# MoE routing: the one-hot gather and gate matrices built on VectorE in place of GpSimd

A Trainium2 kernel in raw Bass, reviewed for correctness before it was run.

## The reference

~~~python
import jax, jax.numpy as jnp
from jax import lax
import numpy as np
D_MODEL = 1024
BATCH = 1
SEQ = 256
DEPTH = 2
N_MIXERS = 2
N_A_LAYERS = (DEPTH + 1) // 2
N_B_LAYERS = DEPTH // 2
RMS_EPS = 1e-6
RWKV_HEAD = 64
RWKV_HEADS = D_MODEL // RWKV_HEAD
LORA_DECAY = 64
LORA_AAA = 64
LORA_GATE = 160
RWKV_GN_EPS = 64e-5
N_SHIFT = 6
RET_HEADS = 4
RET_QK = D_MODEL // RET_HEADS
RET_V = 2 * RET_QK
RET_CHUNK = 128
ROPE_BASE = 10000.0
D_FF = 2816
N_EXPERTS = 8
TOP_K = 2
D_FF_EXPERT = 3584
kernel_name = "hybrid_rwkv7_retnet_moe"
def rmsnorm(x, g):
    xf = x.astype(jnp.float32)
    y = xf * lax.rsqrt(jnp.mean(xf * xf, axis=-1, keepdims=True) + RMS_EPS)
    return (y * g.astype(jnp.float32)).astype(x.dtype)
def token_shift(x):
    return jnp.pad(x, ((0, 0), (1, 0), (0, 0)))[:, :-1]
def rwkv7_time_mix(h, mu, wr, wk, wv, wo, w0, w1, w2, a0, a1, a2, g1, g2,
                   k_k, k_a, r_k, gn_w, gn_b):
    B, T, D = h.shape
    H, N = RWKV_HEADS, RWKV_HEAD
    f32 = jnp.float32
    dx = token_shift(h) - h
    xr = h + dx * mu[0]
    xw = h + dx * mu[1]
    xk = h + dx * mu[2]
    xv = h + dx * mu[3]
    xa = h + dx * mu[4]
    xg = h + dx * mu[5]
    r = xr @ wr
    k = xk @ wk
    v = xv @ wv
    w = -jax.nn.softplus(-(w0 + jnp.tanh(xw @ w1) @ w2)) - 0.5
    a = jax.nn.sigmoid(a0 + (xa @ a1) @ a2)
    g = jax.nn.sigmoid(xg @ g1) @ g2
    kk = (k * k_k).reshape(B, T, H, N).astype(f32)
    kk = kk / jnp.maximum(jnp.sqrt(jnp.sum(kk * kk, axis=-1, keepdims=True)), 1e-12)
    k = k * (1.0 + (a - 1.0) * k_a)
    def heads_tm(t):
        return t.astype(f32).reshape(B, T, H, N).transpose(1, 0, 2, 3)
    decay = jnp.exp(-jnp.exp(w.astype(f32)))
    a_h = heads_tm(a)
    kk_t = kk.transpose(1, 0, 2, 3)
    xs = (heads_tm(r), heads_tm(decay), heads_tm(k), heads_tm(v), -kk_t, kk_t * a_h)
    def step(S, inp):
        r_t, d_t, k_t, v_t, aa_t, bb_t = inp
        sa = jnp.einsum('bhvk,bhk->bhv', S, aa_t)
        S = S * d_t[:, :, None, :] + sa[..., :, None] * bb_t[..., None, :] \
            + v_t[..., :, None] * k_t[..., None, :]
        y = jnp.einsum('bhvk,bhk->bhv', S, r_t)
        return S, y
    S0 = jnp.zeros((B, H, N, N), f32)
    _, y = lax.scan(step, S0, xs)
    y = y.transpose(1, 0, 2, 3)
    mean = jnp.mean(y, axis=-1, keepdims=True)
    var = jnp.mean(jnp.square(y - mean), axis=-1, keepdims=True)
    y = ((y - mean) * lax.rsqrt(var + RWKV_GN_EPS)).reshape(B, T, D)
    y = y * gn_w.astype(f32) + gn_b.astype(f32)
    rh = r.astype(f32).reshape(B, T, H, N)
    kh = k.astype(f32).reshape(B, T, H, N)
    vh = v.astype(f32).reshape(B, T, H, N)
    bonus = jnp.sum(rh * kh * r_k.astype(f32), axis=-1, keepdims=True) * vh
    y = y + bonus.reshape(B, T, D)
    return ((y.astype(h.dtype) * g) @ wo).astype(h.dtype)
def rotate_every_two(t):
    t1 = t[..., ::2]
    t2 = t[..., 1::2]
    return jnp.stack((-t2, t1), axis=-1).reshape(t.shape)
def retention_rotation(t):
    T = t.shape[1]
    angle = 1.0 / (ROPE_BASE ** jnp.linspace(0.0, 1.0, RET_QK // 2, dtype=jnp.float32))
    angle = jnp.repeat(angle, 2)
    pos = jnp.arange(T, dtype=jnp.float32)
    ang = pos[:, None] * angle[None, :]
    sin = jnp.sin(ang)[None, :, None, :]
    cos = jnp.cos(ang)[None, :, None, :]
    return t * cos + rotate_every_two(t) * sin
def retention_mix(h, wq, wk, wv, wg, wo):
    B, T, D = h.shape
    H, dk, dv, C = RET_HEADS, RET_QK, RET_V, RET_CHUNK
    NC = T // C
    f32 = jnp.float32
    q = (h @ wq).astype(f32).reshape(B, T, H, dk)
    k = (h @ wk).astype(f32).reshape(B, T, H, dk) * (dk ** -0.5)
    v = (h @ wv).astype(f32).reshape(B, T, H, dv)
    g = h @ wg
    q = retention_rotation(q)
    k = retention_rotation(k)
    lg = jnp.log(1.0 - 2.0 ** (-5.0 - jnp.arange(H, dtype=f32)))
    n = jnp.arange(C, dtype=f32)
    diff = n[:, None] - n[None, :]
    intra = jnp.where(diff >= 0, jnp.exp(lg[:, None, None] * jnp.maximum(diff, 0.0)), 0.0)
    q_decay = jnp.exp(lg[:, None] * (n[None, :] + 1.0))
    k_decay = jnp.exp(lg[:, None] * (C - 1.0 - n[None, :]))
    chunk_decay = jnp.exp(lg * C)
    def chunks(t):
        return t.reshape(B, NC, C, H, t.shape[-1]).transpose(1, 0, 3, 2, 4)
    def step(R, inp):
        qc, kc, vc = inp
        s = jnp.einsum('bhcd,bhmd->bhcm', qc, kc) * intra[None]
        o = jnp.einsum('bhcm,bhme->bhce', s, vc) \
            + jnp.einsum('bhcd,bhde->bhce', qc, R) * q_decay[None, :, :, None]
        R = R * chunk_decay[None, :, None, None] \
            + jnp.einsum('bhmd,bhme->bhde', kc * k_decay[None, :, :, None], vc)
        return R, o
    R0 = jnp.zeros((B, H, dk, dv), f32)
    _, o = lax.scan(step, R0, (chunks(q), chunks(k), chunks(v)))
    o = o.transpose(1, 0, 3, 2, 4).reshape(B, T, H, dv)
    o = o * lax.rsqrt(jnp.mean(o * o, axis=-1, keepdims=True) + RMS_EPS)
    o = o.reshape(B, T, H * dv).astype(h.dtype)
    return ((jax.nn.silu(g) * o) @ wo).astype(h.dtype)
def swiglu(x, w1, w3, w2):
    return (jax.nn.silu(x @ w1) * (x @ w3)) @ w2
def moe_swiglu(h, router, w1, w3, w2):
    B, T, D = h.shape
    xt = h.reshape(B * T, D)
    logits = (xt @ router).astype(jnp.float32)
    top_val, top_idx = lax.top_k(logits, TOP_K)
    gates = jax.nn.softmax(top_val, axis=-1)
    combine = jnp.sum(jax.nn.one_hot(top_idx, N_EXPERTS, dtype=jnp.float32) * gates[..., None], axis=1)
    out = jnp.zeros((B * T, D), jnp.float32)
    for e in range(N_EXPERTS):
        out = out + combine[:, e:e + 1] * swiglu(xt, w1[e], w3[e], w2[e]).astype(jnp.float32)
    return out.astype(h.dtype).reshape(B, T, D)
def setup_inputs(seed: int = 0) -> dict:
    key = jax.random.key(seed)
    ks = iter(jax.random.split(key, 48))
    D = D_MODEL
    NA, NB = N_A_LAYERS, N_B_LAYERS
    H, N = RWKV_HEADS, RWKV_HEAD
    def nrm(shape, scale):
        return jax.random.normal(next(ks), shape, jnp.float32) * scale
    def uni(shape, lo, hi):
        return jax.random.uniform(next(ks), shape, jnp.float32, lo, hi)
    inp = {}
    inp["x"] = nrm((BATCH, SEQ, D), 1.0)
    inp["norm_mix"] = 1.0 + nrm((DEPTH, D), 0.02)
    inp["norm_ffn"] = 1.0 + nrm((DEPTH, D), 0.02)
    inp["norm_final"] = 1.0 + nrm((D,), 0.02)
    inp["a_mu"] = uni((NA, N_SHIFT, D), 0.0, 1.0)
    inp["a_wr"] = nrm((NA, D, D), D ** -0.5)
    inp["a_wk"] = nrm((NA, D, D), D ** -0.5)
    inp["a_wv"] = nrm((NA, D, D), D ** -0.5)
    inp["a_wo"] = nrm((NA, D, D), D ** -0.5)
    inp["a_w0"] = uni((NA, D), -6.0, 1.0)
    inp["a_w1"] = nrm((NA, D, LORA_DECAY), D ** -0.5)
    inp["a_w2"] = nrm((NA, LORA_DECAY, D), 0.1 * LORA_DECAY ** -0.5)
    inp["a_a0"] = nrm((NA, D), 0.1)
    inp["a_a1"] = nrm((NA, D, LORA_AAA), D ** -0.5)
    inp["a_a2"] = nrm((NA, LORA_AAA, D), 0.1 * LORA_AAA ** -0.5)
    inp["a_g1"] = nrm((NA, D, LORA_GATE), D ** -0.5)
    inp["a_g2"] = nrm((NA, LORA_GATE, D), LORA_GATE ** -0.5)
    inp["a_kk"] = 0.85 + nrm((NA, D), 0.05)
    inp["a_ka"] = 1.0 + nrm((NA, D), 0.05)
    inp["a_rk"] = nrm((NA, H, N), 0.1)
    inp["a_gn_w"] = 1.0 + nrm((NA, D), 0.02)
    inp["a_gn_b"] = nrm((NA, D), 0.02)
    inp["b_wq"] = nrm((NB, D, RET_HEADS * RET_QK), D ** -0.5)
    inp["b_wk"] = nrm((NB, D, RET_HEADS * RET_QK), D ** -0.5)
    inp["b_wv"] = nrm((NB, D, RET_HEADS * RET_V), D ** -0.5)
    inp["b_wg"] = nrm((NB, D, RET_HEADS * RET_V), D ** -0.5)
    inp["b_wo"] = nrm((NB, RET_HEADS * RET_V, D), (RET_HEADS * RET_V) ** -0.5)
    inp["f_w1"] = nrm((NA, D, D_FF), D ** -0.5)
    inp["f_w3"] = nrm((NA, D, D_FF), D ** -0.5)
    inp["f_w2"] = nrm((NA, D_FF, D), D_FF ** -0.5)
    inp["m_router"] = nrm((NB, D, N_EXPERTS), D ** -0.5)
    inp["m_w1"] = nrm((NB, N_EXPERTS, D, D_FF_EXPERT), D ** -0.5)
    inp["m_w3"] = nrm((NB, N_EXPERTS, D, D_FF_EXPERT), D ** -0.5)
    inp["m_w2"] = nrm((NB, N_EXPERTS, D_FF_EXPERT, D), D_FF_EXPERT ** -0.5)
    return inp
def reference(x, norm_mix, norm_ffn, norm_final,
              a_mu, a_wr, a_wk, a_wv, a_wo, a_w0, a_w1, a_w2, a_a0, a_a1, a_a2,
              a_g1, a_g2, a_kk, a_ka, a_rk, a_gn_w, a_gn_b,
              b_wq, b_wk, b_wv, b_wg, b_wo,
              f_w1, f_w3, f_w2,
              m_router, m_w1, m_w3, m_w2):
    h = x
    for i in range(DEPTH):
        j = i // N_MIXERS
        u = rmsnorm(h, norm_mix[i])
        if i % N_MIXERS == 0:
            h = h + rwkv7_time_mix(u, a_mu[j], a_wr[j], a_wk[j], a_wv[j], a_wo[j],
                                   a_w0[j], a_w1[j], a_w2[j], a_a0[j], a_a1[j], a_a2[j],
                                   a_g1[j], a_g2[j], a_kk[j], a_ka[j], a_rk[j],
                                   a_gn_w[j], a_gn_b[j])
        else:
            h = h + retention_mix(u, b_wq[j], b_wk[j], b_wv[j], b_wg[j], b_wo[j])
        u = rmsnorm(h, norm_ffn[i])
        c = i // 2
        if i % 2 == 0:
            h = h + swiglu(u, f_w1[c], f_w3[c], f_w2[c]).astype(h.dtype)
        else:
            h = h + moe_swiglu(u, m_router[c], m_w1[c], m_w3[c], m_w2[c])
    return rmsnorm(h, norm_final)
_drawn_inputs = setup_inputs
def setup_inputs(seed=0):
    import zlib
    import numpy as np
    out = dict(_drawn_inputs(seed))
    spreads = {}
    factors = {'norm_final': 2.992, 'a_w1': 4.64, 'a_w2': 4.962}
    for name, (base, spread) in spreads.items():
        noise = np.random.default_rng([zlib.crc32(name.encode()), seed]).standard_normal(out[name].shape)
        drawn = base * np.exp(spread * noise) if base else spread * noise
        out[name] = __import__('jax').numpy.asarray(drawn.astype(out[name].dtype))
    for name, factor in factors.items():
        out[name] = (out[name] * factor).astype(out[name].dtype)
    return out
~~~

## The kernel before

This version passed the check below.

Parts that the change does not touch are left out, as marked.

~~~python
import math
from contextlib import ExitStack
import numpy as np
import concourse.bass as bass
from concourse import mybir
F32 = mybir.dt.float32
F32R = mybir.dt.float32r
I32 = mybir.dt.int32
ALU = mybir.AluOpType
ACT = mybir.ActivationFunctionType
AX = mybir.AxisListType
P = 128
D = 1024
T = 256
KT = D // P
TT = T // P
EPS = 1e-6
GN_EPS = 64e-5
NH, HN = 16, 64
NP = NH // 2
CH = 64
NC = T // CH
LEVELS = 6
FF = 2816
FT = FF // P
RH, RK, RV = 4, 256, 512
NE = 8
FE = 3584
FJ = FE // 512
SLOT = 4096
R_SLOTS = 10
UNIT = 2048
RING = 6
PAIRS, M_PAIRS = 3, 6
U_W2 = FT
U_Q = U_W2 + FT // 2
U_K = U_Q + RH
U_V = U_K + RH
U_G = U_V + 8
U_O = U_G + 8
PRE = U_O + 8
E_UNITS = 6 * FJ
FIRST = 4
EXTRA = 3
NI = NE + EXTRA
assert E_UNITS % RING == 0 and E_UNITS % M_PAIRS == 0
C_ID, C_ONE, C_TRI, C_IOTA, C_TIE, C_EIDX = 0, 128, 256, 384, 512, 576
C_COLS = 592
(V_NM0, V_NF0, V_NM1, V_NF1, V_MU, V_W0, V_A0, V_KK, V_KA, V_RK) = (0, 1, 2, 3, 4, 10, 11, 12, 13, 14)
P_ROUTER = 15 * KT
P_COLS = P_ROUTER + KT * NE
Q_BO, Q_MASK, Q_SEL, Q_ML, Q_MU, Q_EYE, Q_LEV = 0, 128, 256, 258, 322, 386, 450
Q_COLS = Q_LEV + 2 * LEVELS * 64
def const_tables():
# ... lines 55 to 58 left out
    c[:, C_TRI:C_TRI + P] = i[:, None] <= i[None, :]
    c[:, C_IOTA:C_IOTA + P] = i[None, :] + 1
    e = np.arange(NE)
    c[:, C_TIE:C_TIE + 64] = (e[None, :] < e[:, None]).reshape(-1)
# ... lines 63 to 85 left out
    for h in range(RH):
        lg = math.log(1.0 - 2.0 ** (-5.0 - h))
        for m0, c0, n, at in ((0, 0, 256, 0), (128, 128, 128, 256)):
            dif = (c0 + np.arange(n))[None, :] - (m0 + i)[:, None]
            tab[:, 2 * T + 384 * h + at:2 * T + 384 * h + at + n] = np.where(
                dif >= 0, np.exp(lg * np.maximum(dif, 0)) * RK ** -0.5, 0)
    return c, q, tab
def build(nc, x, consts, qconsts, tabs, params, rows, rstream, pstream, mstream, out):
    ctx = ExitStack()
    with ctx:
        def sb(name, cols, dt=F32):
            return ctx.enter_context(nc.sbuf_tensor(name, [P, cols], dt))
        def sem(name):
            return ctx.enter_context(nc.semaphore(name))
        PAIR_COLS, WORK = PAIRS * 2 * UNIT, 25088
        with nc.sbuf_tensor("mem", [P, RING * UNIT + PAIR_COLS + WORK], F32) as mem:
# ... lines 102 to 104 left out
        with nc.sbuf_tensor("work", [P, WORK], F32) as work:
            pass
        workr = sb("workr", WORK, F32R)
        h = sb("h", TT * D)
        cst = sb("cst", C_COLS)
        par = sb("par", P_COLS)
        small = sb("small", 256)
        route = sb("route", 384)
        itab = sb("itab", 8, I32)
        ps = ctx.enter_context(nc.psum_tensor("ps", [P, 8, 512], F32))
        def slot(p):
# ... lines 116 to 119 left out
        def pair(i):
            n = i % (M_PAIRS if i >= PRE else PAIRS)
            base, at = (pairs_r, n * 2 * UNIT) if n < PAIRS else (workr, 12288 + (n - PAIRS) * 2 * UNIT)
            return base[:, at:at + UNIT], base[:, at + UNIT:at + 2 * UNIT]
        def vec(v, k):
            return par[:, v * KT + k:v * KT + k + 1]
        hv = h[:, :].rearrange("p (t d) -> p t d", t=TT)
        ident = cst[:, C_ID:C_ID + P]
        ones = cst[:, C_ONE:C_ONE + P]
        def blk(n, count=1):
            return mem[:, 3 * SLOT + n * 2048:3 * SLOT + (n + count) * 2048]
# ... lines 131 to 137 left out
        BK = blk(0, 2).rearrange("p (n c x t) -> p n c x t", n=NP, c=NC, x=2)
        BKT = blk(2, 2).rearrange("p (n c k) -> p n c k", n=NP, c=NC)
        BKh = blk(8, 2).rearrange("p (n c k) -> p n c k", n=NP, c=NC)
        UV = blk(12, 2).rearrange("p (c h v) -> p c h v", c=NC, h=NH)
        gtok = blk(14).rearrange("p (t d) -> p t d", t=TT)
        vtok_r = blk(15).rearrange("p (t d) -> p t d", t=TT)
        AR = blk(16, 2).rearrange("p (n c x t) -> p n c x t", n=NP, c=NC, x=2)
# ... lines 145 to 147 left out
        for a, b, c in ((6, 7, 11), (8, 9, 10)):
            bd = [v.rearrange("p (x n s) -> p x n s", x=2, n=NP) for v in (blk(a), blk(b))]
            st = blk(c).rearrange("p (x n s) -> p x n s", x=4, n=NP)
            sets.append(dict(bdM=bd[0][:, 0], bdMT=bd[0][:, 1], bdT=bd[1][:, 0], bdTT=bd[1][:, 1],
                             T=st[:, 0], TT=st[:, 1], W=st[:, 2], WT=st[:, 3], bds=(blk(a), blk(b))))
# ... lines 153 to 161 left out
        lor, sg1, sg2 = lora_sb[:, 0:T], lora_sb[:, T:2 * T], lora_sb[0:32, 2 * T:3 * T]
        gC = small[:, 64:96]
        bon = small[:, 96:128].rearrange("p (t h) -> p t h", t=TT)
        gsum = small[:, 128:144]
        gvar = small[:, 144:160]
        gsd = small[:, 160:176]
        ss = small[:, 0:16]
        sd = small[:, 16:32]
        rstd = small[:, 32:48]
        def wk(a, n, dims="", base=work, **sizes):
            v = base[:, a:a + n]
# ... lines 173 to 185 left out
        ST = wk(20480, 1536, "h c", h=RH)
        rot = wk(0, 1024, "y x t", y=2, x=2)
        osq = wk(1024, 512)
        rss = small[:, 48:56]
        rsd = small[:, 56:64]
        rrs = small[:, 176:184]
        uT3 = wk(2048, 2048, "k t", k=KT)
        s1 = wk(2048, 1024, "b f", b=2)
        act = wk(3072, 1024, "b f", b=2)
        gfin = wk(4096, 1024)
        xeTh, xeTl = (wk(a, 1024, "k s", workr, k=KT) for a in (5120, 6144))
        oh = wk(7168, 256, "t s", t=TT)
        ohg = wk(7424, 256, "t s", t=TT)
        ohT = wk(7680, 256)
        actTh, actTl = (wk(a, 1024, "b g s", workr, b=2, g=4) for a in (8192, 9216))
        ysb = wk(10240, 1024)
        junk = wk(11264, 1024)
        rw = lambda a, n: route[:, a:a + n]
        s_x = sem("x_loaded")
        s_c = sem("tables_loaded")
# ... lines 206 to 267 left out
        s_de = sem("gate_exp_ready")
        s_tabr = sem("routing_ready")
        s_key = sem("places_and_gates_copied")
        s_oh = sem("one_hot_ready")
        s_xg = sem("tokens_gathered")
        s_xh = sem("gathered_high_parts_ready")
        s_xl = sem("gathered_low_parts_ready")
        s_gp = sem("moe_small_bank_ready")
        s_gd = sem("moe_small_stored")
        s_ga = sem("moe_act_high_parts_ready")
# ... lines 278 to 340 left out
        SMALL = 5 + FJ
        N_OT, N_ACT = 5, 6
        BACK = (7, 6, 5, 4)
        block = ctx.enter_context(nc.Block())
        @block.sync
        def _(sp):
# ... lines 347 to 351 left out
                if i == R_SLOTS - 1:
                    sp.wait_ge(s_ygT, 4)
                sp.dma_start(slot(i % 2), rstream[i]).then_inc(s_ra[i % 2], 16)
            for i in range(RING):
                if i in (2, 4):
                    sp.wait_ge(s_acc, i)
                sp.dma_start(unit(i), pstream[i]).then_inc(s_w[i % RING], 16)
            peeled = (PRE - RING) % RING
            for i in range(RING, RING + peeled):
                sp.wait_ge(s_lo, i - RING + 1)
                sp.dma_start(unit(i), pstream[i]).then_inc(s_w[i % RING], 16)
            with sp.Fori(0, (PRE - RING - peeled) // RING) as g:
                for j in range(RING):
                    i = RING + peeled + j
                    sp.wait_ge(s_lo, g * RING + (i - RING + 1))
                    sp.dma_start(unit(i), pstream[bass.ds(g * RING + i, 1), :, :].rearrange(
                        "a p n -> p (a n)")).then_inc(s_w[i % RING], 16)
            with sp.Fori(0, NE * E_UNITS // RING) as g:
                for j in range(RING):
                    i = PRE + j
                    sp.wait_ge(s_lo, g * RING + (i - RING + 1))
                    sp.dma_start(unit(i), mstream[bass.ds(g * RING + j, 1), :, :].rearrange(
                        "a p n -> p (a n)")).then_inc(s_w[i % RING], 16)
            sp.wait_ge(s_tabr, 1)
            extras = sp.value_load(itab[0:1, 0:1], min_val=0, max_val=EXTRA)
            for n in range(EXTRA):
                with sp.If(extras > n):
                    e = sp.value_load(itab[0:1, n + 1:n + 2], min_val=0, max_val=NE - 1)
                    base = PRE + (NE + n) * E_UNITS
                    with sp.Fori(0, E_UNITS // RING) as g:
                        for j in range(RING):
                            i = base + j
                            sp.wait_ge(s_lo, g * RING + (i - RING + 1))
                            sp.dma_start(unit(i), mstream[bass.ds(e * E_UNITS + g * RING + j, 1), :, :]
                                         .rearrange("a p n -> p (a n)")).then_inc(s_w[i % RING], 16)
                with sp.Else():
                    sp.nop()
            sp.wait_ge(s_fin, TT)
            sp.dma_start(out, xn_).then_inc(s_out, 16)
            sp.wait_ge(s_out, 16)
        @block.gpsimd
        def _(pool):
            chain = [0]
            def link(ins):
                chain[0] += 1
                ins.then_inc(p_step, 1)
                pool.wait_ge(p_step, chain[0])
            nc.gpsimd.memset(blk(12, 2), 0.0).then_inc(s_pz, 1)
            pool.wait_ge(s_nt, 4)
            nc.gpsimd.memset(d1T, 0.0).then_inc(s_pz, 1)
            pool.wait_ge(s_pe, J_V + 4)
            pool.wait_ge(s_pz, 2)
            for c in range(NC):
                r0 = 64 * (c % 2)
                nc.gpsimd.tensor_copy(UV[r0:r0 + 64, c], vtok_r[r0:r0 + 64, c // 2, :].rearrange(
                    "p (h v) -> p h v", h=NH)).then_inc(s_uv, 1)
                pool.wait_ge(s_uv, c + 1)
            pool.wait_ge(s_BK, 4)
            pool.wait_ge(s_AR, 3)
            nc.gpsimd.memset(sets[0]["bds"][0], 0.0).then_inc(s_zset, 1)
            nc.gpsimd.memset(sets[0]["bds"][1], 0.0).then_inc(s_zset, 1)
            pool.wait_ge(s_job, 8)
            nc.gpsimd.memset(sets[1]["bds"][0], 0.0).then_inc(s_zset, 1)
            nc.gpsimd.memset(sets[1]["bds"][1], 0.0).then_inc(s_zset, 1)
            pool.wait_ge(s_pj, J_V + 4)
            nc.gpsimd.memset(mem[:, SLOT + 2048:2 * SLOT], 0.0).then_inc(s_zset, 1)
            pool.wait_ge(*stored(("Z", 0, 0)))
            pool.wait_ge(s_uv, NC)
            pool.wait_ge(s_q, 48)
            v4 = vtok_r.rearrange("p t (h v) -> p (t h) v", h=NH)
            link(nc.gpsimd.tensor_tensor(v4, v4, bon.rearrange("p t h -> p (t h)").unsqueeze(2).to_broadcast(
                [P, TT * NH, HN]), ALU.mult))
            link(nc.gpsimd.tensor_tensor(vtok_r, vtok_r, gnb.unsqueeze(1).to_broadcast([P, TT, D]), ALU.add))
            nc.gpsimd.tensor_tensor(vtok_r, vtok_r, gtok, ALU.mult).then_inc(s_cb, 1)
            nc.gpsimd.tensor_tensor(gtok, gtok, gnw.unsqueeze(1).to_broadcast([P, TT, D]), ALU.mult).then_inc(s_cb, 1)
            def one_hot(column):
                for t in range(TT):
                    nc.gpsimd.tensor_copy(small[:, 192 + t:193 + t], column(192 + (NI + 1) * t))
                    ins = nc.gpsimd.tensor_copy(small[:, 194 + t:195 + t], column(224 + (NI + 1) * t))
                ins.then_inc(s_key, 1)
                return ins
            def one_hot_rows():
                for t in range(TT):
                    nc.gpsimd.tensor_scalar(oh[:, t, :], cst[:, C_IOTA:C_IOTA + P], small[:, 192 + t:193 + t], None,
                                            ALU.is_equal)
                    ins = nc.gpsimd.tensor_scalar(ohg[:, t, :], cst[:, C_IOTA:C_IOTA + P], small[:, 192 + t:193 + t],
                                                  small[:, 194 + t:195 + t], ALU.is_equal, ALU.mult)
                ins.then_inc(s_oh, 1)
            pool.wait_ge(s_tabr, 1)
            one_hot(lambda at: route[:, at:at + 1])
            pool.wait_ge(s_key, 1)
            one_hot_rows()
            extras = pool.value_load(itab[0:1, 0:1], min_val=0, max_val=EXTRA)
            with pool.Fori(0, extras + NE) as e:
                pool.wait_ge(s_tabr, 1)
                pool.wait_ge(s_gp, e * SMALL + N_OT)
                one_hot(lambda at: route[:, bass.ds(e + (at + 1), 1)])
                pool.wait_ge(s_tabr, 1)
                pool.wait_ge(s_key, e + 2)
                one_hot_rows()
        @block.scalar
        def _(a):
            a.dma_start(cst[:, :], consts).then_inc(s_c, 16)
            a.dma_start(par[:, :], params).then_inc(s_c, 16)
            a.dma_start(qc, qconsts).then_inc(s_q, 16)
            a.dma_start(gnw, rows[0:1, :].to_broadcast([P, D])).then_inc(s_q, 16)
            a.dma_start(gnb, rows[1:2, :].to_broadcast([P, D])).then_inc(s_q, 16)
            act_f = nc.scalar.activation
            def norm_squares(n):
                if n == 0:
                    a.wait_ge(s_x, 16)
                else:
                    a.wait_ge(s_h, 4 * n)
                for t in range(TT):
                    act_f((xn_ if n else xn0)[:, t, :], hv[:, t, :], ACT.Square,
                          accum_out=ss[:, 2 * n + t:2 * n + t + 1]).then_inc(s_ss, 1)
                a.wait_ge(s_ms, n + 1)
                act_f(sd[:, 2 * n:2 * n + 2], rstd[:, 2 * n:2 * n + 2], ACT.Sqrt).then_inc(s_sd, 1)
            def norm_gain(n, v, dst):
                a.wait_ge(s_nt, 4 * (n + 1))
                for k in (0, 1, 4, 5):
                    act_f(dst[:, k, :], ps[:, k // 2, (k % 2) * T:(k % 2 + 1) * T], ACT.Copy, scale=vec(v, k)).then_inc(s_uTa, 1)
            def norm_high(n, v):
                for k in range(KT):
                    if k % 2 == 0:
                        a.wait_ge(s_nt, 4 * n + k // 2 + 1)
                    act_f(uTh[:, k, :], ps[:, k // 2, (k % 2) * T:(k % 2 + 1) * T], ACT.Copy,
                          scale=vec(v, k)).then_inc(s_uTa, 1)
            def split(i):
                a.wait_ge(s_w[i % RING], 16 * (i // RING + 1))
                if i >= PAIRS:
                    a.wait_ge(s_pu, i - PAIRS + 1)
                act_f(pair(i)[0], unit(i), ACT.Copy).then_inc(s_hi, 1)
            a.wait_ge(s_c, 32)
            norm_squares(0)
            norm_gain(0, V_NM0, uT_r)
            def take(j):
                a.wait_ge(s_pj, j + 1)
                return ps[:, j % 8, :]
            b = take(J_T1)
            act_f(lor[0:64, :], b[0:64, 0:T], ACT.Tanh)
            act_f(lor[64:128, :], b[64:128, 0:T], ACT.Copy).then_inc(s_pe, 1)
            b = take(J_G1)
            act_f(sg1, b[:, 0:T], ACT.Sigmoid)
            act_f(sg2, b[0:32, T:2 * T], ACT.Sigmoid).then_inc(s_pe, 1)
            for base, dst, v in ((J_W, dT, V_W0), (J_A, aT, V_A0)):
                for q in range(4):
                    b = take(base + q)
                    for i in range(2):
                        k = 2 * q + i
                        ins = act_f(fm(dst)[:, k, :], b[:, i * T:(i + 1) * T], ACT.Sigmoid, bias=vec(v, k))
                    ins.then_inc(s_pe, 1)
            a.wait_ge(s_pe, J_A + 4)
            act_f(dT, dT, ACT.Exp, scale=-math.exp(-0.5)).then_inc(s_d, 1)
            for q in range(4):
                b = take(J_G + q)
                act_f(gtok[:, q % 2, (q // 2) * 512:(q // 2 + 1) * 512], b, ACT.Copy).then_inc(s_pe, 1)
            for base, dst in ((J_K, kT), (J_R, rT)):
                for q in range(4):
                    b = take(base + q)
                    act_f(dst[:, q * 512:(q + 1) * 512], b, ACT.Copy).then_inc(s_pe, 1)
                if base == J_K:
                    a.wait_ge(s_kkr, 1)
                    a.wait_ge(s_g, 1)
                    act_f(sqT, kkT, ACT.Square).then_inc(s_sq, 1)
            for q in range(4):
                b = take(J_SS + q)
                act_f(sqT[:, q * 512:(q + 1) * 512], b, ACT.Sqrt).then_inc(s_pe, 1)
            for q in range(4):
                b = take(J_V + q)
                act_f(vtok_r[:, q % 2, (q // 2) * 512:(q // 2 + 1) * 512], b, ACT.Copy).then_inc(s_pe, 1)
            for j in jobs:
                kind, c, n = j
                bank = ps[:, number[j] % 8, :]
                up = 64 * (1 - c % 2)
# ... lines 527 to 614 left out
            act_f(rw(48, 2), rw(44, 2), ACT.Exp).then_inc(s_de, 1)
            a.wait_ge(s_tabr, 1)
            extras = a.value_load(itab[0:1, 0:1], min_val=0, max_val=EXTRA)
            a.wait_ge(s_pu, PRE)
            def gathered_high(before):
# ... lines 620 to 629 left out
            gathered_high(0)
            with a.Fori(0, extras + NE) as e:
                def split_e(lo, hi):
                    for n in range(lo, hi):
# ... lines 634 to 637 left out
                def act_high(i):
                    a.wait_ge(s_gp, e * SMALL + (N_ACT + i))
                    act_f(actTh[:, i % 2], ps[:, 6 + i % 2, :].rearrange("p (g s) -> p g s", g=4),
                          ACT.Copy).then_inc(s_ga, 1)
# ... lines 642 to 656 left out
                gathered_high(e * 2 + 2)
            store_output(extras + NE)
            a.wait_ge(s_gd, (extras + NE) * SMALL + 4)
            for t in range(TT):
                if t:
# ... lines 662 to 666 left out
        def _(v):
            chain = [0]
            V = nc.vector
# ... lines 670 to 679 left out
            def norm_scale(n, dst):
# ... lines 681 to 684 left out
                v.wait_ge(s_sd, n + 1)
                rsqrt(m, r, small[:, 184:186])
                for t in range(TT):
                    V.tensor_scalar(dst[:, t, :], hv[:, t, :], r[:, t:t + 1], None, ALU.mult).then_inc(s_xn, 1)
# ... lines 689 to 747 left out
            link(V.tensor_tensor(aT, kkT, aT, ALU.mult))
            c4 = lambda z: z.rearrange("p (n c t) -> p n c t", n=NP, c=NC)
            v.wait_ge(s_mix, 6)
            for o in range(2):
                for pos, src in ((o, kmT), (1 - o, aT)):
                    V.tensor_tensor(BK[:, :, o::2, pos, :], c4(src)[:, :, o::2, :], c4(giT)[:, :, o::2, :],
                                    ALU.mult).then_inc(s_BK, 1)
            c3 = lambda z: z.rearrange("p (c t) -> p c t", t=CH)
            A3 = AR.rearrange("p n c x t -> p (n c) x t")
            V.scalar_tensor_tensor(out=A3[:, :, 0, 1:CH], in0=c3(kkT)[:, :, 1:CH], scalar=-1.0,
# ... lines 758 to 768 left out
            v.wait_ge(s_q, 48)
            lev = lambda n, up: qc[:, Q_LEV + 128 * n + 64 * up:Q_LEV + 128 * n + 64 * up + 64]
            for j in jobs:
                kind, c, n = j
# ... lines 773 to 839 left out
                if kind == "Y" and n == 1 and c % 2:
                    t = c // 2
                    y = yS[:, t]
                    tmp = UV[:, 0]
                    bc = lambda z: z.unsqueeze(2).to_broadcast([P, NH, HN])
                    v.wait_ge(*stored(j))
                    link(V.tensor_reduce(gsum, y, AX.X, ALU.add))
# ... lines 847 to 878 left out
            v.wait_ge(s_tab, 16)
            both = lambda a: tab[:, a:a + T].unsqueeze(1).to_broadcast([P, 2, T])
            for j in rjobs:
                kind, i, who = j
# ... lines 883 to 934 left out
            rank = rw(16, 16)
            tie = cst[:, C_TIE:C_TIE + 64].rearrange("p (e f) -> p e f", e=NE)
            for t in range(TT):
                mine = lg[:, t, :].unsqueeze(2).to_broadcast([P, NE, NE])
                other = lg[:, t, :].unsqueeze(1).to_broadcast([P, NE, NE])
                V.tensor_tensor(big4[:, t], other, mine, ALU.is_gt)
                link(V.tensor_tensor(eq[:, t], other, mine, ALU.is_equal))
                link(V.tensor_tensor(eq[:, t], eq[:, t], tie, ALU.mult))
            link(V.tensor_tensor(rw(64, 128), rw(64, 128), rw(192, 128), ALU.add))
            link(V.tensor_reduce(rank, big, AX.X, ALU.add))
            is0, is1 = rw(64, 16), rw(80, 16)
            V.tensor_scalar(is0, rank, 0.0, None, ALU.is_equal)
            link(V.tensor_scalar(is1, rank, 1.0, None, ALU.is_equal))
            mask = rw(96, 16)
            V.tensor_tensor(mask, is0, is1, ALU.add).then_inc(s_ms2, 1)
            lgf = rw(0, 16)
            pick = rw(112, 32)
            V.tensor_tensor(rw(112, 16), lgf, is0, ALU.mult)
            link(V.tensor_tensor(rw(128, 16), lgf, is1, ALU.mult))
            link(V.tensor_reduce(rw(40, 4), pick.rearrange("p (x e) -> p x e", e=NE), AX.X, ALU.add))
            V.tensor_tensor(rw(44, 2), rw(42, 2), rw(40, 2), ALU.subtract).then_inc(s_dt, 1)
            v.wait_ge(s_de, 1)
            link(V.tensor_scalar(rw(50, 2), rw(48, 2), 1.0, None, ALU.add))
            link(V.reciprocal(rw(50, 2), rw(50, 2)))
            link(V.tensor_tensor(rw(52, 2), rw(48, 2), rw(50, 2), ALU.mult))
            for t in range(TT):
                V.tensor_scalar(rw(64 + 8 * t, 8), rw(64 + 8 * t, 8), rw(50 + t, 1), None, ALU.mult)
                ins = V.tensor_scalar(rw(80 + 8 * t, 8), rw(80 + 8 * t, 8), rw(52 + t, 1), None, ALU.mult)
            link(ins)
            keys = rw(192, TT * (NI + 1)).rearrange("p (t i) -> p t i", t=TT)
            gates = rw(224, TT * (NI + 1)).rearrange("p (t i) -> p t i", t=TT)
            V.memset(keys[:, :, NI:NI + 1], 0.0)
            V.memset(gates[:, :, NI:NI + 1], 0.0)
            m3 = mask.rearrange("p (t e) -> p t e", t=TT)
            V.tensor_tensor(gates[:, :, 0:NE], is0.rearrange("p (t e) -> p t e", t=TT),
                            is1.rearrange("p (t e) -> p t e", t=TT), ALU.add)
            v.wait_ge(s_cum, 1)
            V.tensor_tensor(keys[:, :, 0:NE], m3, ps[:, 7, 32:48].rearrange("p (t e) -> p t e", t=TT), ALU.mult)
            over, order = rw(256, NE), rw(264, NE)
            link(V.tensor_scalar(over, ps[:, 7, 48:56], float(P), None, ALU.is_gt))
            link(V.tensor_tensor_scan(order, ones[:, 0:NE], over, 0.0, ALU.mult, ALU.add))
            selx = rw(272, EXTRA * NE).rearrange("p (n e) -> p n e", n=EXTRA)
            for n in range(EXTRA):
                link(V.tensor_scalar(selx[:, n, :], order, float(n + 1), None, ALU.is_equal))
                link(V.tensor_tensor(selx[:, n, :], selx[:, n, :], over, ALU.mult))
            tmp = rw(112, TT * EXTRA * NE)
            tmp4 = tmp.rearrange("p (t n e) -> p t n e", t=TT, n=EXTRA)
            for src, dst in ((keys, keys), (gates, gates)):
                for t in range(TT):
                    for n in range(EXTRA):
                        ins = V.tensor_tensor(tmp4[:, t, n, :], src[:, t, 0:NE], selx[:, n, :], ALU.mult)
                link(ins)
                link(V.tensor_reduce(dst[:, :, NE:NI], tmp4, AX.X, ALU.add))
            link(V.tensor_scalar(keys[:, :, NE:NI], keys[:, :, NE:NI], float(P), None, ALU.subtract))
            tab4 = rw(304, 4)
            V.tensor_copy(tab4[:, 0:1], order[:, NE - 1:NE])
            for n in range(EXTRA):
                ins = V.tensor_tensor(tmp4[:, 0, n, :], cst[:, C_EIDX:C_EIDX + NE], selx[:, n, :], ALU.mult)
            link(ins)
            link(V.tensor_reduce(tab4[:, 1:4], tmp4[:, 0], AX.X, ALU.add))
            V.tensor_copy(itab[:, 0:4], tab4).then_inc(s_tabr, 1)
            v.wait_ge(s_tabr, 1)
            extras = v.value_load(itab[0:1, 0:1], min_val=0, max_val=EXTRA)
            def gathered_low(before):
                for g in range(2):
                    v.wait_ge(s_xh, before + g + 1)
                    for q in range(4):
                        k = 4 * g + q
                        ins = V.scalar_tensor_tensor(out=xeTl[:, k, :], in0=ps[:, 2 + g, q * P:(q + 1) * P],
                                                     scalar=vec(V_NF1, k), in1=xeTh[:, k, :].bitcast(F32),
                                                     op0=ALU.mult, op1=ALU.subtract)
                    ins.then_inc(s_xl, 1)
            def add_back(done):
                for q in range(4):
                    v.wait_ge(s_gp, done + (q + 1))
                    t, c = q // 2, q % 2
                    dst = hv[:, t, c * 512:(c + 1) * 512]
                    V.tensor_tensor(dst, dst, ps[:, BACK[q], :], ALU.add).then_inc(s_gd, 1)
            gathered_low(0)
            with v.Fori(0, extras + NE) as e:
                def split_e(lo, hi):
                    for n in range(lo, hi):
                        i = PRE + n
                        v.wait_ge(s_hi, e * E_UNITS + (i + 1))
                        V.tensor_tensor(pair(i)[1], unit(i), pair(i)[0].bitcast(F32), ALU.subtract).then_inc(s_lo, 1)
                def act_low(i):
                    v.wait_ge(s_ga, e * FJ + (i + 1))
                    V.tensor_tensor(actTl[:, i % 2], ps[:, 6 + i % 2, :].rearrange("p (g s) -> p g s", g=4),
                                    actTh[:, i % 2].bitcast(F32), ALU.subtract).then_inc(s_gd, 1)
                split_e(0, M_PAIRS)
                for j in range(FJ):
                    u, end = first_unit(j) + M_PAIRS, min(first_unit(j + 1) + M_PAIRS, E_UNITS)
                    split_e(u, u + 1)
                    if j == 1:
                        v.wait_ge(s_gp, e * SMALL + N_OT)
                        V.tensor_copy(ohT, ps[:, 7, 0:T]).then_inc(s_gd, 1)
                    if j:
                        act_low(j - 1)
                    split_e(u + 1, min(u + 3, end))
                    v.wait_ge(s_m1, e * FJ + (j + 1))
                    v.wait_ge(s_w3, e * FJ + (j + 1))
                    V.tensor_tensor(act[:, j % 2, :], s1[:, j % 2, :], ps[:, 2 * (j % 2) + 1, :],
                                    ALU.mult).then_inc(s_ma, 1)
                    if j == 0:
                        add_back(e * SMALL)
                    split_e(u + 3, end)
                act_low(FJ - 1)
                gathered_low(e * 2 + 2)
                v.wait_ge(s_gd, (e + 1) * SMALL)
            add_back((extras + NE) * SMALL)
            v.wait_ge(s_gd, (extras + NE) * SMALL + 4)
            norm_scale(4, xn_)
            v.wait_ge(s_xn, 10)
            v.wait_ge(s_gf, 16)
            for t in range(TT):
                V.tensor_tensor(xn_[:, t, :], xn_[:, t, :], gfin, ALU.mult).then_inc(s_fin, 1)
        @block.tensor
        def _(pe):
            owed = []
            def M(*args, **kw):
                ins = nc.tensor.matmul(*args, **kw)
                if owed:
                    ins.then_inc(owed.pop(), 1)
                return ins
            def transposes(n):
                xn = xn_ if n else xn0
                pe.wait_ge(s_xn, 2 * n + 2)
                for q in range(4):
                    for k in (2 * q, 2 * q + 1):
                        for t in range(TT):
                            ins = nc.tensor.transpose(ps[:, q, (k % 2) * T + t * P:(k % 2) * T + (t + 1) * P],
                                                      xn[:, t, k * P:(k + 1) * P], ident)
                            if owed:
                                ins.then_inc(owed.pop(), 1)
                    ins.then_inc(s_nt, 1)
            def u_ready(n):
                pe.wait_ge(s_uTa, (4, 12, 20, 24)[n])
                pe.wait_ge(s_uTd, (4, 12, 20, 24)[n])
            def M3(dst, left, right, start, stop, **kw):
                M(dst, left[0], right[0], start=start, stop=False, **kw)
                M(dst, left[0], right[1], start=False, stop=False, **kw)
                return M(dst, left[1], right[0], start=False, stop=stop, **kw)
            def parts(hl, *index):
                return tuple(z[(slice(None),) + index] for z in hl)
            pe.wait_ge(s_c, 32)
            transposes(0)
            def job(j):
                if j >= 8:
                    pe.wait_ge(s_pe, j - 7)
                return ps[:, j % 8, :]
            def arrived(i):
                pe.wait_ge(s_ra[i % 2], 16 * (i // 2 + 1))
                return slot(i % 2)
            u_ready(0)
            wa = arrived(0)
            l1 = wa[:, 0:KT * 288].rearrange("p (k n) -> p k n", k=KT)
            l2 = wa[:, KT * 288:KT * 288 + D]
            b = job(J_T1)
            for m in range(2):
                pe.wait_ge(s_mix, m + 1)
                for k in range(KT):
                    ins = M(b[64 * m:64 * m + 64, 0:T], l1[:, k, 64 * m:64 * m + 64], mix[m][:, k, :],
                            start=(k == 0), stop=(k == KT - 1))
            ins.then_inc(s_pj, 1)
            b = job(J_G1)
            pe.wait_ge(s_mix, 3)
            for lo, n, dst in ((128, 128, b[:, 0:T]), (256, 32, b[0:32, T:2 * T])):
                for k in range(KT):
                    ins = M(dst, l1[:, k, lo:lo + n], mix[0][:, k, :], start=(k == 0), stop=(k == KT - 1))
            ins.then_inc(s_pj, 1)
            pe.wait_ge(s_pe, 1)
            for base, r in ((J_W, slice(0, 64)), (J_A, slice(64, 128))):
# ... lines 1107 to 1144 left out
            for j in jobs:
# ... lines 1146 to 1171 left out
                elif kind == "M":
                    r = slice(64 * (n % 2), 64 * (n % 2) + 64)
                    for p_ in range(NP):
                        A_, B_ = AR[r, p_, c, 0, :], BK[r, p_, c, 1 - c % 2, :]
# ... lines 1176 to 1364 left out
            pe.wait_ge(s_ms2, 1)
            tri = cst[:, C_TRI:C_TRI + P]
            m0, m1 = rw(96, 8), rw(104, 8)
            M(ps[:, 7, 32:40], tri, m0, start=True, stop=True)
# ... lines 1369 to 1371 left out
            M(ps[:, 7, 48:56], ones, m1, start=False, stop=True).then_inc(s_cum, 1)
            def gather(item):
                pe.wait_ge(s_oh, item + 1)
                for g in range(2):
                    for q in range(4):
                        k = 4 * g + q
                        for t in range(TT):
                            ins = M(ps[:, 2 + g, q * P:(q + 1) * P], xn_[:, t, k * P:(k + 1) * P], oh[:, t, :],
                                    start=(t == 0), stop=(t == TT - 1))
                    ins.then_inc(s_xg, 1)
            def send_back(item):
                pe.wait_ge(s_ye, item + 1)
                for q in range(4):
                    t, c = q // 2, q % 2
                    for i in range(2):
                        ins = M(ps[:, BACK[q], i * 256:(i + 1) * 256], ohT[:, t * P:(t + 1) * P],
                                ysb[:, c * 512 + i * 256:c * 512 + (i + 1) * 256], start=True, stop=True)
                    ins.then_inc(s_gp, 1)
            gather(0)
            extras = pe.value_load(itab[0:1, 0:1], min_val=0, max_val=EXTRA)
            with pe.Fori(0, extras + NE) as e:
                def units(n, dims, **sizes):
                    pe.wait_ge(s_lo, e * E_UNITS + (PRE + n + 1))
# ... lines 1395 to 1406 left out
                def transpose_act(i):
                    pe.wait_ge(s_ma, e * FJ + (i + 1))
                    pe.wait_ge(s_gd, e * SMALL + (N_ACT + i - 2 if i else 2))
                    for g in range(4):
                        ins = nc.tensor.transpose(ps[:, 6 + i % 2, g * P:(g + 1) * P],
                                                  act[:, i % 2, g * P:(g + 1) * P], ident)
                        if owed:
                            ins.then_inc(owed.pop(), 1)
                    ins.then_inc(s_gp, 1)
                def output(i):
                    pe.wait_ge(s_gd, e * SMALL + (N_ACT + i))
                    for half in range(2):
                        w = units(first_unit(i + 1) + 4 * (i < FJ - 1) + half, "g n", g=2)
# ... lines 1420 to 1427 left out
                for j in range(FJ):
# ... lines 1429 to 1431 left out
                    if j == 1:
                        pe.wait_ge(s_gd, e * SMALL + 1)
                        for t in range(TT):
                            ins = nc.tensor.transpose(ps[:, 7, t * P:(t + 1) * P], ohg[:, t, :], ident)
                            if owed:
                                ins.then_inc(owed.pop(), 1)
                        ins.then_inc(s_gp, 1)
                    if j:
                        transpose_act(j - 1)
# ... lines 1441 to 1447 left out
                output(FJ - 1)
            send_back(extras + NE)
def kernel(**inputs):
    import concourse.bacc as _bacc
    from concourse.bass_utils import run_bass_kernel_spmd as _run
    g = {k: np.asarray(v) for k, v in inputs.items()}
    def cols(w, n=512):
# ... lines 1455 to 1493 left out
    aps = [nc.dram_tensor(k, v.shape, mybir.dt.from_np(v.dtype), kind="ExternalInput").ap() for k, v in arrays.items()]
    out = nc.dram_tensor("out", (P, TT, D), F32, kind="ExternalOutput").ap()
# ... lines 1496 to 1499 left out
~~~

## The change

For each expert pass the kernel needs two one-hot matrices, `oh` (which token fills which slot) and `ohg` (the same, weighted by the gate). The change moves their construction from the GpSimd stream to the Vector stream, which already produces the keys and gates in `route`. Item 0 is built before `gathered_low(0)`. Item `e + 1` is built in pass `e` at `j == 2`, after the transposes of the current `ohg` are known to be done, and GpSimd no longer takes part in the MoE loop.

~~~diff
--- before.py
+++ after.py
@@ -423,33 +423,8 @@
                 [P, TT * NH, HN]), ALU.mult))
             link(nc.gpsimd.tensor_tensor(vtok_r, vtok_r, gnb.unsqueeze(1).to_broadcast([P, TT, D]), ALU.add))
             nc.gpsimd.tensor_tensor(vtok_r, vtok_r, gtok, ALU.mult).then_inc(s_cb, 1)
             nc.gpsimd.tensor_tensor(gtok, gtok, gnw.unsqueeze(1).to_broadcast([P, TT, D]), ALU.mult).then_inc(s_cb, 1)
-            def one_hot(column):
-                for t in range(TT):
-                    nc.gpsimd.tensor_copy(small[:, 192 + t:193 + t], column(192 + (NI + 1) * t))
-                    ins = nc.gpsimd.tensor_copy(small[:, 194 + t:195 + t], column(224 + (NI + 1) * t))
-                ins.then_inc(s_key, 1)
-                return ins
-            def one_hot_rows():
-                for t in range(TT):
-                    nc.gpsimd.tensor_scalar(oh[:, t, :], cst[:, C_IOTA:C_IOTA + P], small[:, 192 + t:193 + t], None,
-                                            ALU.is_equal)
-                    ins = nc.gpsimd.tensor_scalar(ohg[:, t, :], cst[:, C_IOTA:C_IOTA + P], small[:, 192 + t:193 + t],
-                                                  small[:, 194 + t:195 + t], ALU.is_equal, ALU.mult)
-                ins.then_inc(s_oh, 1)
-            pool.wait_ge(s_tabr, 1)
-            one_hot(lambda at: route[:, at:at + 1])
-            pool.wait_ge(s_key, 1)
-            one_hot_rows()
-            extras = pool.value_load(itab[0:1, 0:1], min_val=0, max_val=EXTRA)
-            with pool.Fori(0, extras + NE) as e:
-                pool.wait_ge(s_tabr, 1)
-                pool.wait_ge(s_gp, e * SMALL + N_OT)
-                one_hot(lambda at: route[:, bass.ds(e + (at + 1), 1)])
-                pool.wait_ge(s_tabr, 1)
-                pool.wait_ge(s_key, e + 2)
-                one_hot_rows()
         @block.scalar
         def _(a):
             a.dma_start(cst[:, :], consts).then_inc(s_c, 16)
             a.dma_start(par[:, :], params).then_inc(s_c, 16)
@@ -1009,8 +984,21 @@
                     v.wait_ge(s_gp, done + (q + 1))
                     t, c = q // 2, q % 2
                     dst = hv[:, t, c * 512:(c + 1) * 512]
                     V.tensor_tensor(dst, dst, ps[:, BACK[q], :], ALU.add).then_inc(s_gd, 1)
+            def one_hot(item, column):
+                for t in range(TT):
+                    V.tensor_copy(small[:, 192 + t:193 + t], column(192 + (NI + 1) * t))
+                    ins = V.tensor_copy(small[:, 194 + t:195 + t], column(224 + (NI + 1) * t))
+                ins.then_inc(s_key, 1)
+                v.wait_ge(s_key, item + 1)
+                for t in range(TT):
+                    V.tensor_scalar(oh[:, t, :], cst[:, C_IOTA:C_IOTA + P], small[:, 192 + t:193 + t], None,
+                                    ALU.is_equal)
+                    ins = V.tensor_scalar(ohg[:, t, :], cst[:, C_IOTA:C_IOTA + P], small[:, 192 + t:193 + t],
+                                          small[:, 194 + t:195 + t], ALU.is_equal, ALU.mult)
+                ins.then_inc(s_oh, 1)
+            one_hot(0, lambda at: route[:, at:at + 1])
             gathered_low(0)
             with v.Fori(0, extras + NE) as e:
                 def split_e(lo, hi):
                     for n in range(lo, hi):
@@ -1027,8 +1015,10 @@
                     split_e(u, u + 1)
                     if j == 1:
                         v.wait_ge(s_gp, e * SMALL + N_OT)
                         V.tensor_copy(ohT, ps[:, 7, 0:T]).then_inc(s_gd, 1)
+                    if j == 2:
+                        one_hot(e + 1, lambda at: route[:, bass.ds(e + (at + 1), 1)])
                     if j:
                         act_low(j - 1)
                     split_e(u + 1, min(u + 3, end))
                     v.wait_ge(s_m1, e * FJ + (j + 1))
~~~

## The check

The check is the build for the chip, then a run in the instruction-level simulator with its race detector on. The run must end, and the outputs must be finite and agree with the reference within bounds. The ways it can end:

A. it passes
B. a data race: two accesses to the same memory (SBUF, PSUM or DRAM) that nothing orders, a PSUM bank conflict among them
C. a semaphore race: a wait that different increments can meet, or an increment or clear that is not ordered with a wait and can change what the wait sees
D. deadlock or hang: instructions wait on each other for ever, whether the build finds the cycle, the simulator stops, or the run times out
E. NaN or inf turns up in an output or on the way
F. wrong values: finite, but they differ from the reference by more than the check allows
G. a read of memory that was never written or still holds another tile's data, or an access out of bounds
H. the build refuses the kernel: no space, an operand or instruction that the hardware rules do not allow, or a check of the builder such as low-precision accumulation
I. the chip stops the program with an error

## The review, before the run

**Reuse of `oh` and `ohg` (first risk).** TensorE reads `oh` in `gather(e)` and `ohg` in the transposes of pass `e` at `j == 1`. The Vector rewrite for item `e + 1` comes at `j == 2`.
- One trip earlier in its unrolled body, Vector executes `v.wait_ge(s_gp, e * SMALL + N_OT)`.
- `s_gp` rises 12 per pass: 4 from `send_back`, 1 from the `ohg` transposes, 7 from `transpose_act`. `SMALL` is 5 + 7 = 12, so the fifth increment is the `ohg` transpose.
- `gather(e)` precedes that transpose in TensorE order, so both readers are done. The old Pool code relied on the same wait.

**`small[:, 192:196]`.**
- Read after write: the copies are followed by `v.wait_ge(s_key, item + 1)`. It is needed, because the Trainium skill's "VectorE: DVE Perf Modes" says the drain does not protect a per-partition scalar read on the same engine. The increment sits on the last of four in-order copies.
- Write after read: the previous rows raise `s_oh`, `gather` waits for it, and the later `s_gp` wait brings that back to Vector. For item 0 the path is `one_hot(0)`, `gather(0)`, the transposes of pass 0, then the wait at `j == 1`.
- The other visible columns of `small` end at 186, so none overlap.

**Semaphore counts.**
- `s_key`: item 0 raises it to 1 and waits for 1. Item `e + 1` raises it to `e + 2` and waits for `e + 2`. Vector is the only incrementer left.
- `s_oh`: one increment per item, `extras + NE + 1` in total. `gather(item)` waits for `item + 1`.
- `s_gd` has no new increment, so waits such as `e * SMALL + (N_ACT + i)` keep their meaning.

**Deadlock.**
- `one_hot(0)` stands before `gathered_low(0)`, which needs `gather(0)`, which needs `s_oh >= 1`. The order is right.
- In the loop the new block waits only on Vector's own `s_key`.
- `gather(e + 1)` is in lines not shown, but its place is bounded. It fills banks 2 and 3, which odd `j` uses up to `j == 5`, and `gathered_high` and `gathered_low` read them at the end of the pass. It must therefore come after `j == 5`, long after Vector's `j == 2`.
- Pool's stream now ends after its second `s_cb` increment. No visible wait depends on anything else it used to do.

**First write into work columns 7168 to 7680.** Earlier phases used this memory, including the `bds` blocks that Pool cleared. Pool learned it was free only from Vector's `s_tabr`, so Vector knows at least as much. TensorE's `s_oh` wait likewise inherits Vector's history instead of Pool's.

**Source data.** The last writes of `keys` and `gates` are covered by `link`, and Vector has passed `v.wait_ge(s_tabr, 1)`. The in-loop `s_tabr` waits on Pool guarded Vector's writes and are not needed on Vector itself. Vector already reads `cst` through `tie` and `ones`, from the same load as `C_IOTA`.

**Indices.** The largest dynamic column is 224 + 12 + 1 + 10 = 247, below 384. Item 11 reads column `NI`, which is memset to 0; iota starts at 1, so nothing matches. The expression `e + (at + 1)` is the old one, on a Vector loop with the same bounds.

**Operand rules and numerics.** All operands are fp32 in SBUF from partition 0, and the two pointer scalars share a dtype. The comparison and product are the same operations as before, the comparison on exact small integers.

**Least trusted place:** the register-addressed `route[:, bass.ds(e + (at + 1), 1)]` inside Vector's large loop, for register use at build, together with the unseen position of `gather(e + 1)`. Pool built the same form, and Vector already evaluates many loop expressions.

Chances: A 89%, B 3%, C 1%, D 2%, E 0.5%, F 1.5%, G 0.5%, H 2%, I 0.5%.

Forecast: A

## The result

The version passed the check.

## An earlier try

An earlier version of this change was refused by the build:

~~~text
AssertionError: tensor_tensor on nc.gpsimd: is_equal with in0 dt.float32, in1 dt.float32 and out dt.float32 has no Pool-engine datapath: with a floating-point out the Pool engine runs only pow, or add, subtract and mult on floating-point inputs (neuron-cc: NCC_IBIR766 "the Pool engine only supports pow/add/subtract/mult for float TensorTensor", or NCC_IXCG966 / NCC_IXCG083 when in0 is a 32- or 64-bit integer); use nc.vector.tensor_tensor
  line 1495, in kernel: build(nc, *aps, out)
  line 392, in build: @block.gpsimd
  line 445, in _: one_hot(0)
  line 435, in one_hot: ins = nc.gpsimd.tensor_tensor(oh[:, t, :], cst[:, C_IOTA:C_IOTA + P],
~~~

From that version to this one:

~~~diff
--- before.py
+++ after.py
@@ -418,42 +418,18 @@
             pool.wait_ge(*stored(("Z", 0, 0)))
             pool.wait_ge(s_uv, NC)
             pool.wait_ge(s_q, 48)
             v4 = vtok_r.rearrange("p t (h v) -> p (t h) v", h=NH)
             link(nc.gpsimd.tensor_tensor(v4, v4, bon.rearrange("p t h -> p (t h)").unsqueeze(2).to_broadcast(
                 [P, TT * NH, HN]), ALU.mult))
             link(nc.gpsimd.tensor_tensor(vtok_r, vtok_r, gnb.unsqueeze(1).to_broadcast([P, TT, D]), ALU.add))
             nc.gpsimd.tensor_tensor(vtok_r, vtok_r, gtok, ALU.mult).then_inc(s_cb, 1)
             nc.gpsimd.tensor_tensor(gtok, gtok, gnw.unsqueeze(1).to_broadcast([P, TT, D]), ALU.mult).then_inc(s_cb, 1)
-            def key_and_gate(column):
-                for t in range(TT):
-                    nc.gpsimd.tensor_copy(small[:, 192 + t:193 + t], column(192 + (NI + 1) * t))
-                    ins = nc.gpsimd.tensor_copy(small[:, 194 + t:195 + t], column(224 + (NI + 1) * t))
-                ins.then_inc(s_key, 1)
-            def one_hot(before):
-                pool.wait_ge(s_key, before + 1)
-                for t in range(TT):
-                    ins = nc.gpsimd.tensor_tensor(oh[:, t, :], cst[:, C_IOTA:C_IOTA + P],
-                                                  small[:, 192 + t:193 + t].to_broadcast([P, P]), ALU.is_equal)
-                ins.then_inc(s_key, 1)
-                pool.wait_ge(s_key, before + 2)
-                for t in range(TT):
-                    ins = nc.gpsimd.tensor_tensor(ohg[:, t, :], oh[:, t, :],
-                                                  small[:, 194 + t:195 + t].to_broadcast([P, P]), ALU.mult)
-                ins.then_inc(s_oh, 1)
-            pool.wait_ge(s_tabr, 1)
-            key_and_gate(lambda at: route[:, at:at + 1])
-            one_hot(0)
-            extras = pool.value_load(itab[0:1, 0:1], min_val=0, max_val=EXTRA)
-            with pool.Fori(0, extras + NE) as e:
-                pool.wait_ge(s_gp, e * SMALL + N_OT)
-                key_and_gate(lambda at: route[:, bass.ds(e + (at + 1), 1)])
-                one_hot(e * 2 + 2)
         @block.scalar
         def _(a):
             a.dma_start(cst[:, :], consts).then_inc(s_c, 16)
             a.dma_start(par[:, :], params).then_inc(s_c, 16)
             a.dma_start(qc, qconsts).then_inc(s_q, 16)
             a.dma_start(gnw, rows[0:1, :].to_broadcast([P, D])).then_inc(s_q, 16)
             a.dma_start(gnb, rows[1:2, :].to_broadcast([P, D])).then_inc(s_q, 16)
             act_f = nc.scalar.activation
             def norm_squares(n):
@@ -1003,36 +979,51 @@
                                                      scalar=vec(V_NF1, k), in1=xeTh[:, k, :].bitcast(F32),
                                                      op0=ALU.mult, op1=ALU.subtract)
                     ins.then_inc(s_xl, 1)
             def add_back(done):
                 for q in range(4):
                     v.wait_ge(s_gp, done + (q + 1))
                     t, c = q // 2, q % 2
                     dst = hv[:, t, c * 512:(c + 1) * 512]
                     V.tensor_tensor(dst, dst, ps[:, BACK[q], :], ALU.add).then_inc(s_gd, 1)
+            def one_hot(item, column):
+                for t in range(TT):
+                    V.tensor_copy(small[:, 192 + t:193 + t], column(192 + (NI + 1) * t))
+                    ins = V.tensor_copy(small[:, 194 + t:195 + t], column(224 + (NI + 1) * t))
+                ins.then_inc(s_key, 1)
+                v.wait_ge(s_key, item + 1)
+                for t in range(TT):
+                    V.tensor_scalar(oh[:, t, :], cst[:, C_IOTA:C_IOTA + P], small[:, 192 + t:193 + t], None,
+                                    ALU.is_equal)
+                    ins = V.tensor_scalar(ohg[:, t, :], cst[:, C_IOTA:C_IOTA + P], small[:, 192 + t:193 + t],
+                                          small[:, 194 + t:195 + t], ALU.is_equal, ALU.mult)
+                ins.then_inc(s_oh, 1)
+            one_hot(0, lambda at: route[:, at:at + 1])
             gathered_low(0)
             with v.Fori(0, extras + NE) as e:
                 def split_e(lo, hi):
                     for n in range(lo, hi):
                         i = PRE + n
                         v.wait_ge(s_hi, e * E_UNITS + (i + 1))
                         V.tensor_tensor(pair(i)[1], unit(i), pair(i)[0].bitcast(F32), ALU.subtract).then_inc(s_lo, 1)
                 def act_low(i):
                     v.wait_ge(s_ga, e * FJ + (i + 1))
                     V.tensor_tensor(actTl[:, i % 2], ps[:, 6 + i % 2, :].rearrange("p (g s) -> p g s", g=4),
                                     actTh[:, i % 2].bitcast(F32), ALU.subtract).then_inc(s_gd, 1)
                 split_e(0, M_PAIRS)
                 for j in range(FJ):
                     u, end = first_unit(j) + M_PAIRS, min(first_unit(j + 1) + M_PAIRS, E_UNITS)
                     split_e(u, u + 1)
                     if j == 1:
                         v.wait_ge(s_gp, e * SMALL + N_OT)
                         V.tensor_copy(ohT, ps[:, 7, 0:T]).then_inc(s_gd, 1)
+                    if j == 2:
+                        one_hot(e + 1, lambda at: route[:, bass.ds(e + (at + 1), 1)])
                     if j:
                         act_low(j - 1)
                     split_e(u + 1, min(u + 3, end))
                     v.wait_ge(s_m1, e * FJ + (j + 1))
                     v.wait_ge(s_w3, e * FJ + (j + 1))
                     V.tensor_tensor(act[:, j % 2, :], s1[:, j % 2, :], ps[:, 2 * (j % 2) + 1, :],
                                     ALU.mult).then_inc(s_ma, 1)
                     if j == 0:
                         add_back(e * SMALL)
~~~

## Which parts matter

Each of these was run through the same check:

- the change without its part at lines 427 to 451 (from `def one_hot(column):`) of the kernel before: failed with a data race ("RaceCondition: Single-core race (core 0) / WRITE(small) without proper synchronization with prior op WRITE(small) which is Pool instruction #21, but this WRITE is only synchronized with Pool instructions through #20. / Prior Instruction I-526 :  PL TensorCopy wait:S[routing_ready]>=1 out=[dt.float32@small_set+192:[[256, 128], [1, 1]]] in=[dt.float32@route_set+192:[[384, 128], [1, 1]]] ")
- the change without its part at lines 1031 to 1031 (from `if j:`) of the kernel before: deadlocked ("DeadlockException: Deadlock detected! / simulate(): machine quiescent with 48 timeline(s) still parked — deadlock: /   core 0 I-1571: parked on SemWait { wait: SyncWait { sync_type: semaphore, id: 174, ant_name: Some("tokens_gathered"), wait_mode: sem_ge_reg, wait_value: None, wait_reg: Some("Activation_tmp_1568") }, receive_overhead_ns: 8 }")

## Why

The change holds because the matrices keep one builder, and every wait that ordered Pool's work has an equivalent on Vector.

**One owner of `small`, `oh`, `ohg`, `s_key` and `s_oh`.** Adding the Vector block without deleting the Pool block was run and failed with a race on `small`. The prior writer is a Pool TensorCopy into `small_set+192`, held only by `routing_ready >= 1`, which is the first copy for item 0. The other writer is not named in the printed text. The only visible writer of that column outside the Pool block is `V.tensor_copy(small[:, 192 + t:193 + t], ...)`. Both streams would also have raised `s_key` and `s_oh`, but the race was reported first.

**One build per gather.** In code order, TensorE runs `gather(0)` before its loop, with `pe.wait_ge(s_oh, item + 1)`. Vector runs `one_hot(0, ...)`, which raises `s_oh` to 1, before `gathered_low(0)`. Each later gather needs one more.
- Leaving out the call at `if j == 2:` was run and deadlocked.
- `s_oh` then stays at 1, so the gather of item 1 cannot pass. ScalarE is parked on `tokens_gathered` with a register value, which fits `gathered_high(e * 2 + 2)` at the end of its loop body.
- So ScalarE waits for TensorE, and TensorE waits for an increment that no remaining instruction makes. The trip is not printed. By the count it is the first.

**Reuse of `oh` and `ohg`.** Vector passes `v.wait_ge(s_gp, e * SMALL + N_OT)` at `j == 1`, before the rewrite at `j == 2`. In pass `e`, `s_gp` rises four times from `send_back` and a fifth time after the transposes of `ohg`. `N_OT` is 5 and `SMALL` is 12, equal to the 12 increments of a pass. `gather(e)` stands earlier in the same TensorE stream, so both readers have finished. Moving the call ahead of that wait would let Vector overwrite `ohg` under the transposes (not run).

**Scalars in `small`.** The rows read `small` as per-partition scalars just after the copies write them. `v.wait_ge(s_key, item + 1)` separates the two. One increment per item matches `item + 1`, and in the loop `e + 2`. Dropping that wait would leave a same-engine read after write unordered (not run).

**Wait cycles.** The block in the loop waits only on Vector's own `s_key`, so Vector gains no wait on another engine. TensorE's `s_oh` wait now depends on Vector reaching `j == 2` instead of on Pool, and the passing run met no cycle there.

**Indices.** The largest column is 236 + 10 + 1 = 247, below the 384 columns of `route`. It is the `NI` entry of the gates. The `NI` entries of keys and gates are both memset to 0, and the iota starts at 1, so that key matches nothing.

**The earlier try.** It kept the work on Pool with `tensor_tensor` and `is_equal` on fp32. The build refused it because Pool runs only pow, add, subtract and mult there. The version before the change used `tensor_scalar` with `is_equal` on Pool and passed, so the refusal covers the `tensor_tensor` form, not the comparison on Pool as such.

**What the evidence does not settle.** The line of `gather(e + 1)` is not printed. No run removed the `s_key` wait or moved the `j == 2` call. No timing is shown, so whether the move pays is open.

## On a chip

Nothing shown was run on a chip. The Trainium skill's "VectorE: DVE Perf Modes" reports that trn2 reads a per-partition scalar stale when the very next Vector instruction uses it with no semaphore between, and that one intervening Vector instruction also removed the fault. Here three Vector instructions lie between each copy and its first reader, so the measured case does not arise even without the wait; `v.wait_ge(s_key, item + 1)` is what orders the read by a semaphore and should stay. Whether the extra Vector instructions cost or save time is left open, since no measurement is shown.

## The review in hindsight

The forecast was right. The deciding step was tying the rewrite at `j == 2` to `v.wait_ge(s_gp, e * SMALL + N_OT)` one unrolled trip earlier, with the count of 12 increments per pass. With that the reuse of `oh` and `ohg` was closed by a line.

Two other steps match the runs. "Vector is the only incrementer left" is said of `s_key`; the same single ownership, when lost, showed first as a race on `small`. The count "one increment per item, `extras + NE + 1` in total" is what the deadlocked run breaks.

The place named least trusted, the register-addressed `route` column on Vector, built and ran. The position of `gather(e + 1)` was inferred from bank use, and the passing run does not contradict it.

## What to carry to other kernels

When work moves from one engine's stream to another, remove the old producer in the same change: with both left in, the run here failed with a race on the scratch columns they shared. Count the producer's increments over the prologue and every trip against the consumer's waits, because a missing build inside the loop showed up as a deadlock whose printed waiter sat on a third engine. Check that the operation exists on the target engine in that exact form, since the build refused an fp32 `tensor_tensor` with `is_equal` on Pool while `tensor_scalar` with it had passed.
